# A change to a kernel

A Trainium2 kernel in Tile. Each change is traced through the code before it is run; then its result is given, and at the end why.

## The inputs

From the reference program:

~~~python
D_MODEL = 1024
BATCH = 1
SEQ = 1024
DEPTH = 2
N_MIXERS = 2
N_DIFF = (DEPTH + 1) // 2
N_GLA = DEPTH // 2
DIFF_HEADS = 8
DIFF_HEAD_DIM = 64
DIFF_V_DIM = 2 * DIFF_HEAD_DIM
DIFF_WIDTH = DIFF_HEADS * 2 * DIFF_HEAD_DIM
ROPE_THETA = 10000.0
Q_BLOCK = 128
LAMBDA_INIT_STD = 0.1
GLA_HEADS = 4
GLA_KEY_DIM = D_MODEL // 2
GLA_VAL_DIM = D_MODEL
GLA_DK = GLA_KEY_DIM // GLA_HEADS
GLA_DV = GLA_VAL_DIM // GLA_HEADS
GLA_GATE_RANK = 16
GLA_GATE_TEMP = 16.0
GLA_CHUNK = 64
D_FF = 2816
CONV_WIDTH = 3
NORM_EPS = 1e-6
kernel_name = 'hybrid_diffattn_gla_convffn'
_drawn_inputs = setup_inputs
def setup_inputs(seed: int = 0) -> dict:
    key = jax.random.key(seed)
    ks = jax.random.split(key, 20)
    f32 = jnp.float32
    def w(k, shape, fan_in):
        return jax.random.normal(k, shape, f32) * (fan_in ** -0.5)
    def gain(k, shape):
        return 1.0 + 0.01 * jax.random.normal(k, shape, f32)
    return {
        'x': jax.random.normal(ks[0], (BATCH, SEQ, D_MODEL), f32),
        'norm_mix': gain(ks[1], (DEPTH, D_MODEL)),
        'norm_ffn': gain(ks[2], (DEPTH, D_MODEL)),
        'norm_final': gain(ks[3], (D_MODEL,)),
        'diff_w_qkv': w(ks[4], (N_DIFF, D_MODEL, 3 * DIFF_WIDTH), D_MODEL),
        'diff_w_o': w(ks[5], (N_DIFF, DIFF_WIDTH, D_MODEL), DIFF_WIDTH),
        'diff_lambda': LAMBDA_INIT_STD * jax.random.normal(ks[6], (N_DIFF, 4, DIFF_HEAD_DIM), f32),
        'diff_subln': gain(ks[7], (N_DIFF, DIFF_V_DIM)),
        'gla_w_in': w(ks[8], (N_GLA, D_MODEL, 2 * GLA_KEY_DIM + 2 * GLA_VAL_DIM), D_MODEL),
        'gla_w_a1': w(ks[9], (N_GLA, D_MODEL, GLA_GATE_RANK), D_MODEL),
        'gla_w_a2': w(ks[10], (N_GLA, GLA_GATE_RANK, GLA_KEY_DIM), GLA_GATE_RANK),
        'gla_b_a': 0.1 * jax.random.normal(ks[11], (N_GLA, GLA_KEY_DIM), f32),
        'gla_norm': gain(ks[12], (N_GLA, GLA_DV)),
        'gla_w_o': w(ks[13], (N_GLA, GLA_VAL_DIM, D_MODEL), GLA_VAL_DIM),
        'ffn_w_up': w(ks[14], (DEPTH, D_MODEL, 2 * D_FF), D_MODEL),
        'ffn_conv_w': w(ks[15], (DEPTH, CONV_WIDTH, 2 * D_FF), CONV_WIDTH),
        'ffn_conv_b': 0.01 * jax.random.normal(ks[16], (DEPTH, 2 * D_FF), f32),
        'ffn_w_down': w(ks[17], (DEPTH, D_FF, D_MODEL), D_FF),
    }
def setup_inputs(seed=0):
    import zlib
    import numpy as np
    out = dict(_drawn_inputs(seed))
    spreads = {}
    factors = {'norm_mix': 3.114,
     'norm_ffn': 5.679,
     'norm_final': 35.906,
     'diff_subln': 5.497,
     'gla_norm': 64.0,
     'ffn_conv_b': 5.743,
     'gla_b_a': 2.875}
    for name, (base, spread) in spreads.items():
        noise = np.random.default_rng([zlib.crc32(name.encode()), seed]).standard_normal(out[name].shape)
        drawn = base * np.exp(spread * noise) if base else spread * noise
        out[name] = __import__('jax').numpy.asarray(drawn.astype(out[name].dtype))
    for name, factor in factors.items():
        out[name] = (out[name] * factor).astype(out[name].dtype)
    return out
~~~

## The kernel

This version passes the check below.

~~~python
import math
from contextlib import ExitStack
import numpy as np
import concourse.bass as bass
import concourse.tile as tile
from concourse import mybir
from concourse._compat import with_exitstack
F32 = mybir.dt.float32
F32R = mybir.dt.float32r
I32 = mybir.dt.int32
AF = mybir.ActivationFunctionType
ALU = mybir.AluOpType
PSUM = bass.MemoryType.PSUM
DRAM = bass.MemoryType.DRAM
P = 128
D = 1024
T = 1024
NT = T // P
KT = D // P
EPS = 1e-6
HEADS = 8
ROPE_THETA = 10000.0
LAMBDA_INIT = 0.8 - 0.6 * math.exp(-0.3 * 0)
NEG = -1.0e30
GH = 4
DK = 128
DV = 256
CH = 128
NCH = T // CH
LEVELS = (64, 32, 16, 8, 4, 2, 1)
FF = 2816
NF = FF // P
GROUP = 2
LAST = 4
ON_POOL = ()
UNITS = (0, 1, 0, 1, 1, 1, 1, 1)
UNITS_FIRST = (0, 0, 1, 1, 1, 1, 1, 1)
@with_exitstack
def trunk(ctx, tc, x, norm_mix, norm_ffn, norm_final, wqk, wv, w_o, lam_in, subln,
          gqk, gv, gr, ga1, ga2, gba, gnorm, g_o, wup, conv, wdn,
          cos_t, sin_t, causal, lvl_mask, ident_in, out):
    nc = tc.nc
    const = ctx.enter_context(tc.tile_pool(name="const", bufs=1))
    wpool = ctx.enter_context(tc.tile_pool(name="wpool", bufs=2))
    small = ctx.enter_context(tc.tile_pool(name="small", bufs=4))
    slots = ctx.enter_context(tc.tile_pool(name="slots", bufs=1))
    psb = ctx.enter_context(tc.tile_pool(name="psb", bufs=2, space=PSUM))
    psm = ctx.enter_context(tc.tile_pool(name="psm", bufs=4, space=PSUM))
    dram = ctx.enter_context(tc.tile_pool(name="dram", bufs=1, space=DRAM))
    ident = const.tile([P, P], F32, name="ident")
    ones_f = const.tile([P, P], F32, name="ones_f")
    nc.vector.memset(ones_f, 1.0)
    ones = const.tile([P, P], F32R, name="ones")
    nc.vector.tensor_copy(ones, ones_f)
    mhalf = const.tile([P, 1], F32, name="mhalf")
    nc.vector.memset(mhalf, -0.5)
    XH = const.tile([P, NT, KT, P], F32R, name="XH")
    XL = const.tile([P, NT, KT, P], F32R, name="XL")
    o_scr = dram.tile([2 * HEADS, P, T], F32, name="o_scr")
    h_scr = dram.tile([NT, P, D], F32, name="h_scr")
    def f32(ap):
        return ap.bitcast(F32)
    def slot(i, name, dt=F32, shape=None):
        return slots.tile(shape or [P, 1024], dt, name=name, tag=f"s{i}")
    class Ring:
        def __init__(self, ids, dt=F32):
            self.ids, self.n, self.dt = ids, 0, dt
        def __call__(self, name, shape=None, dt=None):
            i = self.ids[self.n % len(self.ids)]
            self.n += 1
            return slot(i, name, dt or self.dt, shape)
    def mm_ps(name):
        return psm.tile([P, 512], F32, name=name, tag="mm")
    def big_ps(name):
        return psb.tile([P, 1024], F32, name=name, tag="big")
    last_load = []
    def staged(src):
        st = wpool.tile([P, 1024], F32, name="st", tag="st", bufs=3)
        last_load.append(nc.sync.dma_start(st, src))
        return st
    order, loaded = [], []
    def prefetch(eng_lo=None):
        while len(loaded) < 2 and order:
            s = order.pop(0)
            loaded.append((s, split_w(s, eng_lo)))
    def load_w(src, eng_lo=None):
        prefetch(eng_lo)
        s, w = loaded.pop(0)
        assert str(s) == str(src), (s, src)
        return w
    def split_w(src, eng_lo=None):
        st = staged(src)
        hi, lo = (wpool.tile([P, 1024], F32R, name="w" + z, tag="w" + z, bufs=2) for z in "hl")
        nc.scalar.copy(hi, st)
        (eng_lo or nc.gpsimd).tensor_tensor(lo, st, f32(hi), op=ALU.subtract)
        return hi, lo
    def load_split(src, ih, il, name, eng_lo=None):
        st = staged(src)
        h, lo = slot(ih, name + "h", F32R), slot(il, name + "l", F32R)
        nc.scalar.copy(h, st)
        (eng_lo or nc.gpsimd).tensor_tensor(lo, st, f32(h), op=ALU.subtract)
        return h, lo
    def mm3(ps, ah, al, bh, bl, first, last):
        nc.tensor.matmul(ps, lhsT=ah, rhs=bh, start=first, stop=False)
        nc.tensor.matmul(ps, lhsT=ah, rhs=bl, start=False, stop=False)
        nc.tensor.matmul(ps, lhsT=al, rhs=bh, start=False, stop=last)
    def project_T(ps, w, hf):
        wh, wl = (z.rearrange("p (k c) -> p k c", k=KT) for z in w)
        pv = ps.rearrange("p (a b) -> p a b", a=4)
        tt = slice(4 * hf, 4 * hf + 4)
        for k in range(KT):
            mm3(pv, wh[:, k, :], wl[:, k, :], XH[:, tt, k, :], XL[:, tt, k, :],
                k == 0, k == KT - 1)
    def project_tok(ps, w2, t):
        for k in range(KT):
            wh, wl = (z.rearrange("p (k c) -> p k c", k=4) for z in w2[k // 4])
            mm3(ps, XH[:, t, k, :], XL[:, t, k, :], wh[:, k % 4, :], wl[:, k % 4, :],
                k == 0, k == KT - 1)
    def half(hf):
        return slice(512 * hf, 512 * hf + 512)
    def load_gain(src):
        return staged(src.broadcast_to([P, D]))
    def norm_scale(src, hn, gain, eng=None):
        ss = small.tile([P, 1], F32, name="ss")
        nc.scalar.activation(hn, src, AF.Square, accum_out=ss)
        ms = small.tile([P, 1], F32, name="ms")
        nc.vector.tensor_scalar(ms, ss, 1.0 / D, EPS, op0=ALU.mult, op1=ALU.add)
        rs = small.tile([P, 1], F32, name="rs")
        nc.gpsimd.tensor_tensor(rs, ms, mhalf, op=ALU.pow)
        (eng or nc.vector).scalar_tensor_tensor(hn, src, rs, gain, op0=ALU.mult, op1=ALU.mult)
        return hn
    def norm_to_X(hn, t):
        for g in range(2):
            pt = mm_ps("pt")
            for j in range(4):
                k = 4 * g + j
                nc.tensor.transpose(pt[:, j * P:(j + 1) * P], hn[:, k * P:(k + 1) * P], ident)
            pv = pt.rearrange("p (a b) -> p a b", a=4)
            dst = (slice(None), t, slice(4 * g, 4 * g + 4), slice(None))
            nc.scalar.copy(XH[dst], pv)
            nc.vector.tensor_tensor(XL[dst], pv, f32(XH[dst]), op=ALU.subtract)
    waiting = []
    def flush(lag=0):
        while len(waiting) > lag:
            norm_to_X(*waiting.pop(0))
    def split_rows(src, i):
        hl = slot(i, "hl", F32R, [P, 2, 512])
        nc.vector.tensor_copy(hl[:, 0, :], src)
        nc.vector.tensor_tensor(hl[:, 1, :], src, f32(hl[:, 0, :]), op=ALU.subtract)
        return hl
    def rstd_rows(hl, y, tmp, n):
        ss = mm_ps("ssp")
        nc.tensor.matmul(ss, lhsT=ones, rhs=hl[:, 0, :], start=True, stop=False)
        nc.tensor.matmul(ss, lhsT=ones, rhs=hl[:, 1, :], start=False, stop=True)
        nc.vector.tensor_scalar(tmp, ss, 1.0 / n, EPS, op0=ALU.mult, op1=ALU.add)
        nc.scalar.activation(y, tmp, AF.Ln)
        nc.scalar.activation(y, y, AF.Exp, scale=-0.5)
        nc.vector.scalar_tensor_tensor(tmp, tmp, -0.5, y, op0=ALU.mult, op1=ALU.mult)
        nc.vector.tensor_tensor(tmp, tmp, y, op=ALU.mult)
        nc.vector.scalar_tensor_tensor(y, tmp, 1.5, y, op0=ALU.add, op1=ALU.mult)
    def accumulate_tile(res, t, pairs, res_src=None):
        old = res[t]
        if old is None:
            old = res[t] = slot(RES[1][t], f"res{t}")
            nc.sync.dma_start(old, res_src(t))
        for dh in range(2):
            ps = mm_ps("pacc")
            for n, ((gh, gl), (wh, wl)) in enumerate(pairs):
                tok = slice(t * P, (t + 1) * P)
                mm3(ps, gh[:, tok], gl[:, tok], wh[:, half(dh)], wl[:, half(dh)],
                    n == 0, n == len(pairs) - 1)
            nc.vector.tensor_tensor(res[t][:, half(dh)], ps, old[:, half(dh)], op=ALU.add)
    RES = ((0, 1, 2, 3, 20, 21, 4, 5), (0, 1, 18, 3, 4, 5, 19, 20))
    HN = ([15, 22], [15, 16])
    G_SLOTS = ({0: (8, 9), 1: (10, 12), 2: (22, 25), 3: (11, 24), 4: (8, 9), 5: (10, 12), 6: (13, 26), 7: (6, 7)},
               {0: (8, 9), 1: (26, 10), 2: (2, 21), 3: (12, 13), 4: (8, 9), 5: (26, 10), 6: (24, 25), 7: (22, 23)})
    W_SLOTS = ({2: (14, 15), 3: (16, 17), 4: (18, 19), 5: (23, 14)},
               {2: (14, 15), 3: (16, 17), 4: (6, 7), 5: (11, 14)})
    class OutProjection:
        def __init__(self, layer, w_out, base, res_src):
            self.layer = layer
            self.hn, self.slots, self.w_slots = Ring(HN[layer]), G_SLOTS[layer], W_SLOTS[layer]
            self.w_out, self.base, self.res_src = w_out, base, res_src
            self.res, self.g, self.pairs = [None] * NT, {}, {}
        def put(self, k, cols, y):
            if k not in self.g:
                ih, il = self.slots[k]
                self.g[k] = slot(ih, "gh", F32R), slot(il, "gl", F32R)
            gh, gl = self.g[k]
            nc.scalar.copy(gh[:, cols], y)
            nc.vector.tensor_tensor(gl[:, cols], y, f32(gh[:, cols]), op=ALU.subtract)
        def prepare(self, ks):
            for k in ks:
                g = self.g.get(k) or load_split(o_scr[self.base + k], *self.slots[k], "g", nc.vector)
                w = load_split(self.w_out[k], *self.w_slots[k], "w", nc.vector if k % 2 else None) if k in self.w_slots else load_w(self.w_out[k])
                self.pairs[k] = g, w
        def first_units(self):
            def begin():
                with tc.issue_after(last_load[-1].ins):
                    for t in range(NT) if self.base == 0 else (0, 1, 3, 4, 5):
                        self.res[t] = slot(RES[self.layer][t], f"res{t}")
                        nc.sync.dma_start(self.res[t], self.res_src(t))
                self.prepare((0, 1))
            return ([begin]
                    + [lambda t=t: accumulate_tile(self.res, t, [self.pairs[0], self.pairs[1]], self.res_src)
                       for t in (range(NT) if self.base == 0 else (0, 1, 4, 5, 3, 2, 6, 7))])
        def rest(self, gain_src):
            self.prepare((2, 3))
            for t in range(NT):
                accumulate_tile(self.res, t, [self.pairs[2], self.pairs[3]])
            self.prepare((4, 6, 7, 5))
            gain = load_gain(gain_src)
            for t in range(NT):
                accumulate_tile(self.res, t, [self.pairs[k] for k in (4, 6, 7, 5)])
                flush(1)
                waiting.append((norm_scale(self.res[t], self.hn("hn"), gain), t))
    def ffn(layer, res, gain_src, after):
        cv = const.tile([P, 2 * NF, 4], F32, name="cv", tag="cv")
        nc.sync.dma_start(cv, conv[layer])
        u_ring = Ring(([25, 11, 24], [2, 6, 7])[layer])
        rest = [i for i in range(27) if i not in u_ring.ids and i not in RES[layer]]
        gh_ring, gl_ring, wd_ring = Ring(rest[:4], F32R), Ring(rest[4:8], F32R), Ring(rest[8:])
        def up_tile(f, u):
            w = load_w(wup[layer, f])
            ps = big_ps("ps_u")
            for hf in range(2):
                project_T(ps[:, half(hf)], w, hf)
                flush()
            nc.scalar.activation(u, ps, AF.Identity, bias=cv[:, f, 3:4], scale=cv[:, f, 2:3])
            nc.vector.scalar_tensor_tensor(u[:, 1:], ps[:, :T - 1], cv[:, f, 1:2], u[:, 1:],
                                           op0=ALU.mult, op1=ALU.add)
            nc.vector.scalar_tensor_tensor(u[:, 2:], ps[:, :T - 2], cv[:, f, 0:1], u[:, 2:],
                                           op0=ALU.mult, op1=ALU.add)
        def gated(f):
            a, b = u_ring("a"), u_ring("b")
            up_tile(f, a)
            up_tile(NF + f, b)
            nc.scalar.activation(a, a, AF.Silu)
            nc.vector.tensor_tensor(a, a, b, op=ALU.mult)
            gh, gl = gh_ring("gh"), gl_ring("gl")
            nc.scalar.copy(gh, a)
            nc.gpsimd.tensor_tensor(gl, a, f32(gh), op=ALU.subtract)
            w = load_split(wdn[layer, f], *(wd_ring.ids[(wd_ring.n + i) % 8] for i in range(2)), "wd")
            wd_ring.n += 2
            return (gh, gl), w
        ready, left = [], NF
        for f in range(NF):
            ready.append(gated(f))
            if len(ready) == GROUP + 1 and left > LAST:
                for t in range(NT):
                    accumulate_tile(res, t, ready[:GROUP])
                ready = ready[GROUP:]
                left -= GROUP
        gain = load_gain(gain_src)
        for t in range(NT):
            accumulate_tile(res, t, ready)
            flush(1)
            after(t, norm_scale(res[t], u_ring("hn"), gain))
    temps = Ring([8, 10])
    def rope_stack_units(h, st, parts=False):
        roped, vt = [temps("qr"), temps("kr")], temps("vt")
        sh = slot(12, "sh")
        QL = slot(9 + 2 * (h % 2), "ql", F32R)
        QH = [slot(4 * (h % 2) + m, f"qh{m}", F32R) for m in range(2)]
        KS = [slot(4 * (h % 2) + 2 + m, f"ks{m}", F32R) for m in range(2)]
        vh, vl = (slot(18 + i, "v" + "hl"[i], F32R) for i in range(2))
        st[h] = QH, QL, KS, vh, vl
        W = {}
        lo, up = slice(0, 64), slice(64, 128)
        def rope(s, hf):
            ps = mm_ps("psq")
            project_T(ps, W[s], hf)
            cols = half(hf)
            nc.vector.stream_shuffle(sh[:, cols], ps, [(i + 16) % 32 for i in range(32)])
            r = roped[s][:, cols]
            nc.vector.tensor_tensor(r, ps, st["cos"][:, cols], op=ALU.mult)
            nc.gpsimd.tensor_tensor(sh[:, cols], sh[:, cols], st["sin"][:, cols], op=ALU.mult)
            nc.gpsimd.tensor_tensor(r, r, sh[:, cols], op=ALU.add)
        def dma(dst, src):
            nc.sync.dma_start(f32(dst), f32(src))
        def stack_q():
            nc.scalar.copy(QH[0], roped[0])
            nc.gpsimd.tensor_tensor(QL, roped[0], f32(QH[0]), op=ALU.subtract)
            dma(QH[1][up], QH[0][up])
            dma(QH[1][lo], QH[0][up])
            dma(QH[0][up], QH[0][lo])
        def stack_k():
            kl = slot(12, "kl", F32R)
            nc.scalar.copy(KS[0], roped[1])
            nc.gpsimd.tensor_tensor(kl, roped[1], f32(KS[0]), op=ALU.subtract)
            dma(KS[1][up], KS[0][up])
            dma(KS[1][lo], kl[up])
            dma(KS[0][up], kl[lo])
        def value(hf):
            ps = mm_ps("psv")
            project_T(ps, W[2], hf)
            nc.scalar.copy(vt[:, half(hf)], ps)
        def value_T():
            for g in range(2):
                ps = mm_ps("psw")
                for j in range(4):
                    nc.tensor.transpose(ps[:, j * P:(j + 1) * P], vt[:, (4 * g + j) * P:(4 * g + j + 1) * P], ident)
                nc.scalar.copy(vh[:, half(g)], ps)
                nc.vector.tensor_tensor(vl[:, half(g)], ps, f32(vh[:, half(g)]), op=ALU.subtract)
        def load(s):
            W[s] = load_w((wqk[2 * h], wqk[2 * h + 1], wv[h])[s], nc.vector if h == 0 else None)
        if parts:
            return load, rope, stack_q, stack_k, value, value_T
        return [lambda: (load(0), rope(0, 0)), lambda: rope(0, 1),
                lambda: (load(1), rope(1, 0), stack_q()), lambda: rope(1, 1),
                lambda: (load(2), value(0), stack_k()), lambda: value(1), value_T]
    def attention_consts(st):
        nc.scalar.preload_act_table_set("natural_log_exp_and_others")
        for name, i, src in (("cos", 20, cos_t), ("sin", 21, sin_t), ("mask", 22, causal)):
            st[name] = slot(i, name)
            nc.sync.dma_start(st[name], src)
        sub = const.tile([P, 1], F32, name="sub")
        nc.sync.dma_start(sub, subln)
        nc.vector.tensor_scalar(sub, sub, 1.0 - LAMBDA_INIT, None, op0=ALU.mult)
        lv = slot(23, "lv")[:, :256].rearrange("p (a b) -> p a b", a=4)
        nc.sync.dma_start(lv, lam_in.broadcast_to([P, 256]).rearrange("p (a b) -> p a b", a=4))
        lp = slot(24, "lp")[:, :64]
        ls = const.tile([P, 2], F32, name="ls")
        lam = const.tile([P, 1], F32, name="lam")
        for i in range(2):
            nc.vector.tensor_tensor(lp, lv[:, 2 * i, :], lv[:, 2 * i + 1, :], op=ALU.mult)
            nc.vector.tensor_reduce(ls[:, i:i + 1], lp, axis=mybir.AxisListType.X, op=ALU.add)
        nc.scalar.activation(ls, ls, AF.Exp)
        nc.vector.tensor_tensor(lam, ls[:, 0:1], ls[:, 1:2], op=ALU.subtract)
        nc.vector.tensor_scalar(lam, lam, LAMBDA_INIT, None, op0=ALU.add)
        st["sub"], st["lam"] = sub, lam
    def attention(st, proj, value_T):
        p1_ring, p2_ring = Ring([23, 24]), Ring([25])
        a_ring = Ring([14, 15, 16, 17], F32R)
        def scores(h, i):
            w = (i + 1) * P
            QH, QL, KS, _, _ = st[h]
            qt = slice(i * P, (i + 1) * P)
            rc = small.tile([P, 2], F32, name="rc")
            sums = small.tile([P, 2], F32, name="sums")
            p = []
            for m in range(2):
                rows = slice(64 * m, 64 * m + 64)
                s_ps = big_ps("s_ps")
                if w == 640:
                    s_ps = s_ps[:, 256:]
                for c, n in ((0, w),) if w <= 512 else ((0, 256), (256, 384)) if w == 640 else ((0, 512), (512, w - 512)):
                    nc.tensor.matmul(s_ps[:, c:c + n], lhsT=QH[m][:, qt], rhs=KS[m][:, c:c + n],
                                     start=True, stop=False)
                    nc.tensor.matmul(s_ps[:, c:c + n], lhsT=QL[rows, qt], rhs=KS[m][rows, c:c + n],
                                     start=False, stop=True)
                pm = (p1_ring, p2_ring)[m](f"p{m}")
                nmax = small.tile([P, 1], F32, name="nmax")
                nc.vector.tensor_tensor_reduce(
                    out=pm[:, :w], in0=s_ps[:, :w], in1=st["mask"][:, T - w:], scale=-0.125,
                    scalar=3.0e38, op0=ALU.add, op1=ALU.min, accum_out=nmax)
                nc.scalar.activation(pm[:, :w], pm[:, :w], AF.Exp, bias=nmax, scale=-1.0,
                                     accum_out=sums[:, m:m + 1])
                p.append(pm)
            nc.vector.reciprocal(rc, sums)
            p1, p2 = p
            nc.gpsimd.tensor_scalar(p2[:, :w], p2[:, :w], rc[:, 1:2], st["lam"], op0=ALU.mult, op1=ALU.mult)
            nc.vector.scalar_tensor_tensor(p1[:, :w], p1[:, :w], rc[:, 0:1], p2[:, :w],
                                           op0=ALU.mult, op1=ALU.subtract)
            return p1
        aT = {}
        def transposes(h, i, a):
            g, b = divmod(i, 2)
            if b == 0:
                aT[h, g] = [[a_ring("a" + z, [P, 4, 256]) for z in "hl"] for _ in range(g // 2 + 1)]
            for j0 in range(0, i + 1, 4):
                n = min(4, i + 1 - j0)
                pt = mm_ps("pta")
                for j in range(j0, j0 + n):
                    nc.tensor.transpose(pt[:, (j - j0) * P:(j - j0 + 1) * P], a[:, j * P:(j + 1) * P], ident)
                pv = pt.rearrange("p (a b) -> p a b", a=4)[:, :n, :]
                ah, al = (z[:, :n, b * P:(b + 1) * P] for z in aT[h, g][j0 // 4])
                nc.scalar.copy(ah, pv)
                nc.vector.tensor_tensor(al, pv, f32(ah), op=ALU.subtract)
        oT = {}
        def values(h, g):
            if g % 2 == 0:
                oT[h] = mm_ps("oT")
            o = oT[h][:, (g % 2) * 256:(g % 2) * 256 + 256]
            vh, vl = st[h][3:]
            nj = 2 * g + 2
            for j in range(nj):
                ah, al = aT[h, g][j // 4]
                q0 = P if j == nj - 1 else 0
                js = slice(j * P, (j + 1) * P)
                mm3(o[:, q0:], vh[:, js], vl[:, js], ah[:, j % 4, q0:], al[:, j % 4, q0:],
                    j == 0, j == nj - 1)
            if g % 2 == 1:
                finish(h, g // 2)
        def finish(h, hf):
            o = oT[h]
            a = slot(13, "sq", F32, [P, 2, 512])
            nc.scalar.activation(a[:, 0, :], o, AF.Square)
            on = slot(27, "on", F32, [P, 512])
            nc.scalar.mul(on, o, st["sub"])
            hl = split_rows(a[:, 0, :], 26)
            def rest():
                y = a[:, 1, :]
                rstd_rows(hl, y, a[:, 0, :], P)
                nc.vector.tensor_tensor(y, on, y, op=ALU.mult)
                if h == HEADS - 1:
                    proj.put(h, half(hf), y)
                else:
                    nc.sync.dma_start(o_scr[h, :, half(hf)], y)
            later.append(rest)
        pend, later = [], []
        def drain():
            while pend:
                h, i, a = pend.pop(0)
                transposes(h, i, a)
                if i % 2 == 1:
                    values(h, i // 2)
        for h in range(HEADS):
            units = rope_stack_units(h + 1, st) if h + 1 < HEADS else proj.first_units()
            next_v = units.pop() if h + 1 < HEADS else None
            for i in range(NT):
                a = scores(h, i)
                for _ in range((UNITS if h else UNITS_FIRST)[i] if h + 1 < HEADS else 1):
                    if units:
                        units.pop(0)()
                while later:
                    later.pop(0)()
                drain()
                if i == 0 and value_T is not None:
                    value_T()
                pend.append((h, i, a))
            if h + 1 == HEADS:
                drain()
            for u in units:
                u()
                while later:
                    later.pop(0)()
            value_T = next_v
    def gla(proj):
        masks = slot(23, "masks", I32, [P, len(LEVELS), P])
        st0 = wpool.tile([P, 1024], F32, name="st", tag="st", bufs=3).bitcast(I32)
        mv = st0[:, :len(LEVELS) * P].rearrange("p (a b) -> p a b", a=len(LEVELS))
        nc.sync.dma_start(mv, lvl_mask)
        nc.gpsimd.tensor_copy(masks, mv)
        gn = const.tile([P, 2], F32, name="gn")
        nc.sync.dma_start(gn, gnorm)
        ba = const.tile([P, GH], F32, name="ba")
        nc.sync.dma_start(ba, gba)
        a2s = wpool.tile([P, 1024], F32, name="st", tag="st", bufs=3)[:, :GH * DK]
        for i in range(P // 16):
            nc.sync.dma_start(a2s[16 * i:16 * i + 16], ga2)
        a2 = slot(25, "a2", F32R)[:, :GH * DK]
        nc.vector.tensor_copy(a2, a2s)
        nc.vector.tensor_tensor(a2[64:128], a2s[64:128], f32(a2[64:128]), op=ALU.subtract)
        z1 = slot(22, "z1", F32R)
        q, k, b, vs, sr, fac = {}, {}, {}, {}, {}, {}
        d_ring = Ring([8, 9, 10, 11])
        def gates():
            st = wpool.tile([P, 1024], F32, name="st", tag="st", bufs=3)
            a1f = st[:, :KT * 16].rearrange("p (k c) -> p k c", k=KT)
            nc.sync.dma_start(a1f, ga1)
            a1 = wpool.tile([P, 1024], F32R, name="wh", tag="wh", bufs=2).rearrange("p (k c) -> p k c", k=KT)
            av = a1.rearrange("p k (n z c) -> p k n z c", n=4, z=2)
            for n in range(4):
                nc.vector.tensor_copy(av[:, :, n, 0], a1f)
                nc.vector.tensor_tensor(av[:, :, n, 1], a1f, f32(av[:, :, n, 0]), op=ALU.subtract)
            for hf in range(2):
                ps = mm_ps("psz")
                pv = ps.rearrange("p (a b) -> p a b", a=4)
                tt = slice(4 * hf, 4 * hf + 4)
                for kk in range(KT):
                    nc.tensor.matmul(pv, lhsT=a1[:, kk, :], rhs=XH[:, tt, kk, :], start=kk == 0, stop=False)
                    nc.tensor.matmul(pv, lhsT=a1[:, kk, :], rhs=XL[:, tt, kk, :], start=False, stop=kk == KT - 1)
                z = z1[:, half(hf)]
                nc.scalar.copy(z, ps)
                for n in (32, 96):
                    nc.vector.tensor_tensor(z[n:n + 32], ps[n:n + 32], f32(z[n:n + 32]), op=ALU.subtract)
        def qk_units(hd):
            q[hd], k[hd] = slot(2 * (hd % 2), "q"), slot(2 * (hd % 2) + 1, "k")
            W = {}
            def unit(s, hf):
                if hf == 0:
                    W[s] = load_w(gqk[2 * hd + s])
                ps = mm_ps("psq")
                project_T(ps, W[s], hf)
                if s == 0:
                    nc.scalar.mul(q[hd][:, half(hf)], ps, DK ** -0.5)
                else:
                    nc.scalar.copy(k[hd][:, half(hf)], ps)
                flush()
            return [lambda s=s, hf=hf: unit(s, hf) for s in range(2) for hf in range(2)]
        def r_units(hd):
            sr[hd] = [slot(6 + e, "r") for e in range(2)]
            W = {}
            def unit(e, hf):
                if hf == 0:
                    W[e] = load_w(gr[2 * hd + e])
                ps = mm_ps("psr")
                project_T(ps, W[e], hf)
                last = nc.scalar.activation(sr[hd][e][:, half(hf)], ps, AF.Silu)
                if e == 1 and hf == 1:
                    with tc.issue_after(getattr(last, "ins", last)):
                        nc.scalar.preload_act_table_set("natural_log_exp_and_others")
            return [lambda e=e, hf=hf: unit(e, hf) for e in range(2) for hf in range(2)]
        def v_units(hd):
            vs[hd] = [[slot(14 + 2 * i + hf, "v" + "hl"[i], F32R, [P, 4, DV]) for hf in range(2)] for i in range(2)]
            W = []
            def unit(t):
                if t == 0:
                    W.extend(load_w(gv[2 * hd + i]) for i in range(2))
                ps = mm_ps("psv")
                project_tok(ps[:, :DV], W, t)
                vh, vl = (z[t // 4][:, t % 4, :] for z in vs[hd])
                nc.scalar.copy(vh, ps[:, :DV])
                nc.vector.tensor_tensor(vl, ps[:, :DV], f32(vh), op=ALU.subtract)
            return [lambda t=t: unit(t) for t in range(NT)]
        def decay(hd):
            b[hd] = slot(4 + hd % 2, "b")
            bb, e = b[hd], slot(12, "e")
            for hf in range(2):
                ps = mm_ps("psg")
                nc.tensor.matmul(ps, lhsT=a2[:, hd * DK:(hd + 1) * DK], rhs=z1[:, half(hf)], start=True, stop=True)
                nc.scalar.activation(e[:, half(hf)], ps, AF.Abs, bias=ba[:, hd:hd + 1])
                nc.vector.tensor_scalar(bb[:, half(hf)], ps, ba[:, hd:hd + 1], 0.0, op0=ALU.add, op1=ALU.min)
            nc.scalar.activation(e, e, AF.Exp, scale=-1.0)
            nc.scalar.activation(e, e, AF.Ln, bias=1.0)
            nc.gpsimd.tensor_tensor(e, bb, e, op=ALU.subtract)
            for c in range(0, T, CH):
                nc.vector.tensor_tensor_scan(bb[:, c:c + CH], ones_f, e[:, c:c + CH], 0.0,
                                             op0=ALU.mult, op1=ALU.add)
        def chunk(z, c):
            return z[:, c * P:(c + 1) * P]
        def level_units(hd):
            acc = slot(24, "acc")
            av = acc.rearrange("p (c i) -> p c i", c=NCH)
            qq, kk, bb = q[hd], k[hd], b[hd]
            def diagonal():
                ps = big_ps("psl")
                for c in range(NCH):
                    nc.tensor.matmul(chunk(ps, c), lhsT=chunk(kk, c), rhs=chunk(qq, c), start=True, stop=True)
                nc.vector.tensor_tensor(av, ps.rearrange("p (c i) -> p c i", c=NCH),
                                        ident[:, None, :].broadcast_to([P, NCH, P]), op=ALU.mult)
            def prepare(m):
                d = d_ring("d")
                def blocks(z):
                    return z.rearrange("p (n w) -> p n w", w=2 * m)
                bv, dv = blocks(bb), blocks(d)
                mid = bv[:, :, m - 1:m].broadcast_to([P, T // (2 * m), m])
                nc.vector.tensor_tensor(dv[:, :, :m], mid, bv[:, :, :m], op=ALU.subtract)
                nc.vector.tensor_tensor(dv[:, :, m:], bv[:, :, m:], mid, op=ALU.subtract)
                nc.scalar.activation(d, d, AF.Exp, scale=1.0 / 16)
                nc.gpsimd.tensor_tensor(dv[:, :, :m], dv[:, :, :m], blocks(kk)[:, :, :m], op=ALU.mult)
                nc.vector.tensor_tensor(dv[:, :, m:], dv[:, :, m:], blocks(qq)[:, :, m:], op=ALU.mult)
                return d
            def put(n, d):
                ps = big_ps("psl")
                pv, dv = (z.rearrange("p (c i) -> p c i", c=NCH) for z in (ps, d))
                ks, qs = slice(0, P - LEVELS[n]), slice(LEVELS[n], P)
                if n > 2:
                    ks = qs = slice(0, P)
                for c in range(NCH):
                    nc.tensor.matmul(pv[ks, c, qs], lhsT=dv[:, c, ks], rhs=dv[:, c, qs], start=True, stop=True)
                if n == 0:
                    nc.vector.tensor_copy(av[ks, :, qs], pv[ks, :, qs])
                else:
                    nc.vector.copy_predicated(av[ks, :, qs], masks[ks, n:n + 1, qs].broadcast_to([ks.stop, NCH, P - qs.start]),
                                              pv[ks, :, qs])
            return av, diagonal, prepare, put
        def across(hd):
            bv = b[hd].rearrange("p (c w) -> p c w", c=NCH)
            tot = bv[:, :, CH - 1:CH]
            fac[hd] = small.tile([P, NCH, 1], F32, name="fac", tag="fac", bufs=2)
            nc.scalar.activation(fac[hd], tot, AF.Exp, scale=1.0 / 16)
            kd, qd = d_ring("kd"), d_ring("qd")
            kv = kd.rearrange("p (c w) -> p c w", c=NCH)
            nc.vector.tensor_tensor(kv, tot.broadcast_to([P, NCH, CH]), bv, op=ALU.subtract)
            nc.scalar.activation(kd, kd, AF.Exp, scale=1.0 / 16)
            nc.scalar.activation(qd, b[hd], AF.Exp, scale=1.0 / 16)
            nc.gpsimd.tensor_tensor(k[hd], kd, k[hd], op=ALU.mult)
            nc.vector.tensor_tensor(q[hd], qd, q[hd], op=ALU.mult)
        def inside(hd, av):
            EH, EL = (slot(18 + i, "e" + "hl"[i], F32R, [P, 4, 2, P]) for i in range(2))
            O = slot(20, "odd", F32R, [P, 2, 4, P])
            for src, hi, lo in ((av[:, 0::2, :], EH[:, :, 0, :], EL[:, :, 0, :]),
                                (av[:, 1::2, :], O[:, 0], O[:, 1])):
                nc.scalar.copy(hi, src)
                nc.gpsimd.tensor_tensor(lo, src, f32(hi), op=ALU.subtract)
            return EH, EL, O
        def cross(hd, A):
            EH, EL, _ = A
            ps = mm_ps("psx")
            for B in range(4):
                nc.tensor.matmul(ps[:, B * P:(B + 1) * P], lhsT=chunk(k[hd], 2 * B), rhs=chunk(q[hd], 2 * B + 1),
                                 start=True, stop=True)
            pv = ps.rearrange("p (c i) -> p c i", c=4)
            nc.scalar.copy(EH[:, :, 1, :], pv)
            nc.vector.tensor_tensor(EL[:, :, 1, :], pv, f32(EH[:, :, 1, :]), op=ALU.subtract)
            for z, own, other in ((k[hd], 0, 1), (q[hd], 1, 0)):
                zv = z.rearrange("p (n c w) -> p n c w", n=4, c=2)[:, :, own, :]
                f = fac[hd].rearrange("p (n c) w -> p n c w", c=2)[:, :, other, :]
                nc.vector.tensor_tensor(zv, zv, f.broadcast_to([P, 4, P]), op=ALU.mult)
        def key_T(hd):
            kT = [d_ring("kt", None, F32R) for _ in range(2)]
            for c0, n in ((0, 4), (4, 2)):
                ps = mm_ps("psk")
                for c in range(n):
                    nc.tensor.transpose(chunk(ps, c), chunk(k[hd], c0 + c), ident)
                cols = slice(c0 * P, (c0 + n) * P)
                nc.scalar.copy(kT[0][:, cols], ps[:, :n * P])
                nc.vector.tensor_tensor(kT[1][:, cols], ps[:, :n * P], f32(kT[0][:, cols]), op=ALU.subtract)
            return kT
        def state(hd, B, kT, S):
            ps = mm_ps("pss")
            vh, vl = vs[hd]
            for i in range(2):
                c = 2 * B + i
                mm3(ps[:, :DV], chunk(kT[0], c), chunk(kT[1], c), vh[c // 4][:, c % 4, :], vl[c // 4][:, c % 4, :],
                    i == 0, i == 1)
            if B == 0:
                nc.vector.tensor_copy(S[:, 0, :], ps[:, :DV])
            else:
                f = small.tile([P, 1], F32, name="f")
                nc.vector.tensor_tensor(f, fac[hd][:, 2 * B, :], fac[hd][:, 2 * B + 1, :], op=ALU.mult)
                nc.vector.scalar_tensor_tensor(S[:, B, :], S[:, B - 1, :], f, ps[:, :DV], op0=ALU.mult, op1=ALU.add)
        def outputs(hd, hf, A, S):
            EH, EL, O = A
            vh, vl = vs[hd]
            o = big_ps("og")
            for e in range(2):
                es = slice(e * P, (e + 1) * P)
                for B in (2 * hf, 2 * hf + 1):
                    c = 512 * e + (B % 2) * 256
                    ov = o[:, c:c + 256]
                    v = [(z[B // 2][:, (2 * B) % 4, es], z[B // 2][:, (2 * B) % 4 + 1, es]) for z in (vh, vl)]
                    mm3(ov.rearrange("p (c i) -> p c i", c=2), v[0][0], v[1][0], EH[:, B], EL[:, B], True, False)
                    mm3(ov[:, P:], v[0][1], v[1][1], O[:, 0, B, :], O[:, 1, B, :], False, B == 0)
                    if B:
                        nc.tensor.matmul(ov, lhsT=S[:, B - 1, es], rhs=q[hd][:, B * 256:B * 256 + 256],
                                         start=False, stop=True)
            return o
        def finish(hd, hf, o):
            a = slot(11 if hd == GH - 1 and hf else 12, "sq", F32, [P, 2, 512])
            nc.scalar.activation(a, o.rearrange("p (e i) -> p e i", e=2), AF.Square)
            for e in range(2):
                r = sr[hd][e][:, half(hf)]
                nc.vector.scalar_tensor_tensor(r, o[:, half(e)], gn[:, e:e + 1], r, op0=ALU.mult, op1=ALU.mult)
            nc.gpsimd.tensor_tensor(a[:, 0, :], a[:, 0, :], a[:, 1, :], op=ALU.add)
            hl = split_rows(a[:, 0, :], 13)
            return lambda: normed(hd, hf, a, hl)
        def normed(hd, hf, a, hl):
            y = a[:, 1, :]
            rstd_rows(hl, y, a[:, 0, :], DV)
            for e in range(2):
                r = sr[hd][e][:, half(hf)]
                nc.vector.tensor_tensor(r, r, y, op=ALU.mult)
                if hd == GH - 1:
                    proj.put(2 * hd + e, half(hf), r)
                else:
                    nc.sync.dma_start(o_scr[HEADS + 2 * hd + e, :, half(hf)], r)
        def run(units, n=1):
            for _ in range(n):
                if units:
                    units.pop(0)()
        for u in qk_units(0):
            u()
        nc.scalar.preload_act_table_set("natural_log_exp_and_others")
        nxt = v_units(0)
        gates()
        run(nxt, 2)
        decay(0)
        for hd in range(GH):
            vu = nxt
            av, diagonal, prepare, put = level_units(hd)
            diagonal()
            ds = []
            for n, m in enumerate(LEVELS):
                ds.append(prepare(m))
                if n >= 1:
                    put(n - 1, ds[n - 1])
                run(vu)
            put(len(LEVELS) - 1, ds[-1])
            run(vu, NT)
            last = hd == GH - 1
            nxt = r_units(hd) + (proj.first_units() if last else qk_units(hd + 1))
            across(hd)
            A = inside(hd, av)
            run(nxt)
            cross(hd, A)
            run(nxt)
            kT = key_T(hd)
            S = slot(21, "S", F32, [P, 3, DV])
            for B in range(3):
                if B < 2:
                    run(nxt)
                state(hd, B, kT, S)
            if not last:
                decay(hd + 1)
            run(nxt, 2)
            rest = finish(hd, 0, outputs(hd, 0, A, S))
            run(nxt, 2)
            rest()
            rest = finish(hd, 1, outputs(hd, 1, A, S))
            run(nxt, 1)
            if not last:
                nxt = v_units(hd + 1)
                run(nxt, 2)
            else:
                run(nxt, 3)
            rest()
            if last:
                run(nxt, NT)
    for h in range(HEADS):
        order += [wqk[2 * h], wqk[2 * h + 1], wv[h]]
    for layer, w_out in enumerate((w_o, g_o)):
        order += [w_out[k] for k in (0, 1, 6, 7)] + [wup[layer, f + n] for f in range(NF) for n in (0, NF)]
        if layer == 0:
            order += [gqk[0], gqk[1]]
            for hd in range(GH):
                order += [gv[2 * hd], gv[2 * hd + 1]]
                order += [gr[2 * hd], gr[2 * hd + 1]]
                order += [gqk[2 * hd + 2], gqk[2 * hd + 3]] if hd + 1 < GH else []
    st = {}
    x_ring, h_ring = Ring([14, 15, 16, 17, 0, 1, 2, 3]), Ring([4, 5, 6, 7])
    xts = []
    for t in range(NT):
        xts.append(x_ring("xt"))
        nc.sync.dma_start(xts[t], x[t * P:(t + 1) * P, :])
        if t == 0:
            nc.sync.dma_start(ident, ident_in)
            gain = load_gain(norm_mix[0:1, :])
        if t == 3:
            prefetch(nc.vector)
    attention_consts(st)
    load, rope, stack_q, stack_k, value, value_T = rope_stack_units(0, st, True)
    for t in range(NT):
        norm_to_X(norm_scale(xts[t], h_ring("hn0"), gain, nc.gpsimd if t in ON_POOL else None), t)
        if t == 3:
            load(0)
            rope(0, 0)
        if t == 5:
            load(1)
            rope(1, 0)
    rope(0, 1)
    rope(1, 1)
    stack_q()
    load(2)
    value(0)
    stack_k()
    value(1)
    proj = OutProjection(0, w_o, 0, lambda t: x[t * P:(t + 1) * P, :])
    attention(st, proj, value_T)
    proj.rest(norm_ffn[0:1, :])
    def keep(t, hn):
        nc.sync.dma_start(h_scr[t], proj.res[t])
        waiting.append((hn, t))
    ffn(0, proj.res, norm_mix[1:2, :], keep)
    proj2 = OutProjection(1, g_o, HEADS, lambda t: h_scr[t])
    gla(proj2)
    proj2.rest(norm_ffn[1:2, :])
    ffn(1, proj2.res, norm_final, lambda t, hn: nc.sync.dma_start(out[t * P:(t + 1) * P, :], hn))
def _constants():
    f4 = np.float32
    pos = np.arange(64)
    quad, r = pos // 32, pos % 32
    freq = 16 * quad + r % 16
    inv = (1.0 / (ROPE_THETA ** (np.arange(0, 64, 2, dtype=np.float64) / 64))).astype(f4)
    ang = (np.arange(T, dtype=f4)[None, :] * inv[freq][:, None]).astype(np.float64)
    sign = np.where(r < 16, -1.0, 1.0)[:, None]
    cos = np.tile(np.cos(ang), (2, 1)).astype(f4)
    sin = np.tile(np.sin(ang) * sign, (2, 1)).astype(f4)
    causal = np.zeros((P, T), f4)
    causal[:, T - P:] = np.where(np.arange(P)[None, :] <= np.arange(P)[:, None], 0.0, NEG)
    j, i = np.arange(P)[:, None], np.arange(P)[None, :]
    masks = np.zeros((P, len(LEVELS), P), np.int32)
    for n, m in enumerate(LEVELS):
        masks[:, n, :] = (j // (2 * m) == i // (2 * m)) & (j % (2 * m) < m) & (i % (2 * m) >= m)
    return cos, sin, causal, masks, np.eye(P, dtype=f4)
def _stationary(w):
    n = w.shape[1] // P
    return np.ascontiguousarray(w.reshape(KT, P, n, P).transpose(2, 1, 0, 3)).reshape(n, P, KT * P)
def _moving(w):
    n = w.shape[1] // 256
    return np.ascontiguousarray(w.reshape(2, 4, P, n, 256).transpose(3, 0, 2, 1, 4)).reshape(2 * n, P, 1024)
def _rope_order():
    pos = np.arange(64)
    quad, r = pos // 32, pos % 32
    one = np.where(r < 16, 16 * quad + r, 32 + 16 * quad + r - 16)
    return np.concatenate([one, 64 + one])
def _layout(a):
    order = _rope_order()
    wq = a["diff_w_qkv"][0]
    qk = _stationary(wq[:, :2048]).reshape(2, HEADS, P, KT, P)[..., order]
    qk = np.ascontiguousarray(qk.transpose(1, 0, 2, 3, 4)).reshape(2 * HEADS, P, 1024)
    wi = a["gla_w_in"][0]
    gqk = _stationary(wi[:, :1024]).reshape(2, GH, P, 1024)
    gqk = np.ascontiguousarray(gqk.transpose(1, 0, 2, 3)).reshape(2 * GH, P, 1024)
    cw = np.concatenate([a["ffn_conv_w"], a["ffn_conv_b"][:, None, :]], axis=1)
    cw = cw.reshape(2, 4, 2 * NF, P).transpose(0, 3, 2, 1)
    cos, sin, causal, masks, eye = _constants()
    return {
        "x": a["x"][0], "norm_mix": a["norm_mix"], "norm_ffn": a["norm_ffn"],
        "norm_final": a["norm_final"][None, :],
        "wqk": qk, "wv": _stationary(wq[:, 2048:]),
        "w_o": a["diff_w_o"][0].reshape(HEADS, P, D),
        "lam": a["diff_lambda"].reshape(1, 256),
        "subln": a["diff_subln"].reshape(P, 1),
        "gqk": gqk, "gv": _moving(wi[:, 1024:2048]), "gr": _stationary(wi[:, 2048:]),
        "ga1": a["gla_w_a1"][0].reshape(KT, P, 16).transpose(1, 0, 2),
        "ga2": a["gla_w_a2"][0], "gba": a["gla_b_a"].reshape(GH, DK).T,
        "gnorm": a["gla_norm"].reshape(2, P).T,
        "g_o": a["gla_w_o"][0].reshape(HEADS, P, D),
        "wup": np.stack([_stationary(w) for w in a["ffn_w_up"]]),
        "conv": cw, "wdn": a["ffn_w_down"].reshape(2, NF, P, D),
        "cos": cos, "sin": sin, "causal": causal, "masks": masks, "eye": eye,
    }
def kernel(**inputs):
    import concourse.bacc as _bacc
    from concourse.bass_utils import run_bass_kernel_spmd as _run
    nc = _bacc.Bacc("TRN2", target_bir_lowering=False, num_devices=1)
    arrays, args = {}, []
    for name, a in _layout({k: np.asarray(v) for k, v in inputs.items()}).items():
        a = np.ascontiguousarray(a)
        arrays[f"in_{name}_dram"] = a
        args.append(nc.dram_tensor(f"in_{name}_dram", a.shape, mybir.dt.from_np(a.dtype), kind="ExternalInput").ap())
    args.append(nc.dram_tensor("out_0_dram", (T, D), F32, kind="ExternalOutput").ap())
    with tile.TileContext(nc, schedule_with_timeline_sim=True) as tc:
        trunk(tc, *args)
    r = _run(nc, [arrays], core_ids=[0])
    return r.results[0]["out_0_dram"].reshape(1, T, D)
~~~

## The check

Each version is built for the chip and then run in the instruction-level simulator with its race detector on. The run must end, and the outputs must be finite and agree with the reference within bounds. A version can fail by a data race, a semaphore race, a deadlock, NaN or inf, wrong values, a read of memory that it has not written, or a refusal by the build. The simulator fills memory that was never written with NaN and refuses most reads of bytes that still belong to an earlier tile. Tile gives a tile its slot at its first write; tiles of one tag take their slots in the order in which the code first writes them, while other ready work may be reordered; a deadlock over slots is found when the kernel is built.

## Change 1, to the kernel above

~~~diff
--- before.py
+++ after.py
@@ -171,7 +171,7 @@
                     n == 0, n == len(pairs) - 1)
             nc.vector.tensor_tensor(res[t][:, half(dh)], ps, old[:, half(dh)], op=ALU.add)
     RES = ((0, 1, 2, 3, 20, 21, 4, 5), (0, 1, 18, 3, 4, 5, 19, 20))
-    HN = ([15, 22], [15, 16])
+    HN = ([15, 22], [15, 16, 11])
     G_SLOTS = ({0: (8, 9), 1: (10, 12), 2: (22, 25), 3: (11, 24), 4: (8, 9), 5: (10, 12), 6: (13, 26), 7: (6, 7)},
                {0: (8, 9), 1: (26, 10), 2: (2, 21), 3: (12, 13), 4: (8, 9), 5: (26, 10), 6: (24, 25), 7: (22, 23)})
     W_SLOTS = ({2: (14, 15), 3: (16, 17), 4: (18, 19), 5: (23, 14)},
~~~

### Trace

1. The diff has one hunk. `HN[1]` goes from `[15, 16]` to `[15, 16, 11]`. It feeds `self.hn = Ring(HN[layer])` of `proj2` (layer 1), so it touches tags s15, s16 and s11 of pool `slots` (bufs=1). Tiles keep shape [P, 1024] F32. No PSUM shape, index or explicit semaphore changes, and `HN[0]` is as before.

2. Where is the ring drawn? Only in `rest`: `waiting.append((norm_scale(self.res[t], self.hn("hn"), gain), t))`. By hand for layer 1: t=0 gets 15, t=1 gets 16, t=2 gets 11, t=3 gets 15, t=4 gets 16, t=5 gets 11, t=6 gets 15, t=7 gets 16.

3. Who holds 15 and 16 at that time? `W_SLOTS[1]` gives pair 2 (14, 15) and pair 3 (16, 17). The last reads of both are in the first loop of `rest`, `accumulate_tile(self.res, t, [self.pairs[2], self.pairs[3]])`, which ends before the second loop. The t=0 and t=1 takes therefore wait only on earlier work, and close.

4. Who holds 11? Earlier users are `d_ring` and the last `sq` in `gla`, `slot(11 if hd == GH - 1 and hf else 12, ...)`. Both are traced before `rest`. Then `self.prepare((4, 6, 7, 5))` runs. For k=5, `W_SLOTS[1][5]` is (11, 14), so `load_split(self.w_out[5], 11, 14, "w", nc.vector)` writes the high half of the weight into s11 by `nc.scalar.copy(h, st)`. This tile is live when the second loop begins.

5. How long is it live? `accumulate_tile(self.res, t, [self.pairs[k] for k in (4, 6, 7, 5)])` reads `wh[:, half(dh)]` of pair 5 for every t from 0 to 7 and both halves. Its last reader is a matmul of t=7, dh=1. With bufs=1, the next tile of tag s11 gets its slot only after that reader.

6. The loop by hand. t=0: accumulate 0, nothing flushed, append 0. t=1: accumulate 1, nothing flushed, append 1. t=2: accumulate 2, flush transposes hn 0, then `nc.scalar.activation(hn, src, AF.Square, accum_out=ss)` first-writes hn 2 in s11. That write must wait for accumulates 3 to 7.

7. Could the scheduler simply run accumulates 3 to 7 ahead of that write? Accumulates 3 and 4 do not read hn 2. Their `pacc` tiles come in the mm tag before any tile that needs hn 2: at t=3 the flush handles hn 1, and accumulate 4 precedes the flush of hn 2. So these can proceed. For its slot s15, tile hn 3 needs the transposes of hn 0, which are available, but its Square also first-writes an `ss` tile and so stays behind the Square of t=2.

8. At t=4, `flush(1)` calls `norm_to_X(hn2, 2)`. It takes `pt = mm_ps("pt")` and its first write is `nc.tensor.transpose(pt[...], hn[...], ident)`, which needs hn 2. The next mm tiles are the second `pt` and then the two `pacc` tiles of t=5. Tag mm has bufs=4, so the question is whether free buffers let `pacc` of t=5 pass a pending `pt`. Tiles of one tag are first written in code order, so `pacc` for t=5 cannot be first-written before this `pt`, however many banks are free.

9. The chain closes: hn 2 waits for the release of the pair 5 weight in s11; the release waits for the matmuls of t=5, 6 and 7; those wait for `pacc` tiles behind `pt` in tag mm; `pt` waits for hn 2. No other engine can break it.

10. Could it instead be a silent overwrite? The weight tile's release depends on all its accessors, later-traced ones included, so hn 2 is never placed over live weights. Wrong values and stale reads are thus not reached.

11. Layer 0 for comparison: `HN[0]` is 15 and 22, while the second-loop weights sit in (18, 19), (23, 14) and the wpool tags. `G_SLOTS[0]` for 4, 6, 7 and 5 uses 8, 9, 13, 26, 6, 7, 10 and 12. None meets 15 or 22, so layer 0 is unaffected. Space does not grow, since s11 already exists with 4 KiB per partition.

12. Weighing: one fault, certain on every schedule, is the slot cycle through s11 and the mm tag in `proj2.rest` between t=2 and t=5. The forecast is a deadlock, most likely found while the kernel is built.

Verdict before the run: it deadlocks (chance of passing: 3 in 100).

### Result

The version deadlocked.

~~~text
DeadlockException: Deadlock detected!
Tile wh_13614 (needed by I-13616, InstTensorCopy from kernel.py::94) is waiting for a slot of tag 'wh' (without tag= or offset=, a tile's tag is its name) of pool 'wpool' (bufs=2); all of that tag's slots are held by wh_13198, wh_13608.
Tile st_14094 (needed by I-14095, InstDMACopy from kernel.py::79) is waiting for a slot of tag 'st' (without tag= or offset=, a tile's tag is its name) of pool 'wpool' (bufs=3); all of that tag's slots are held by st_13612, st_13630, st_14008.
Tile hn_13746 (needed by I-13748, InstActivation from kernel.py::125) is waiting for a slot of tag 's11' of pool 'slots' (bufs=1); all of that tag's slots are held by wh_13626.
If the tiles on a line above must be live at the same time, raise bufs= for their tag or give some of them another tag.
  line 826, in kernel: with tile.TileContext(nc, schedule_with_timeline_sim=True) as tc:
~~~

## Trying a fix

Step 9 found it, with steps 4 to 8 supplying the links: `hn_13746`, the t=2 tile, waits for tag `s11`, held by pair 5's `wh_13626`. The lines for `wh_13614` and `st_14094` are most likely followers of that cycle. A third tag idle throughout the second loop is needed.

~~~diff
--- before.py
+++ after.py
@@ -172,5 +172,5 @@
             nc.vector.tensor_tensor(res[t][:, half(dh)], ps, old[:, half(dh)], op=ALU.add)
     RES = ((0, 1, 2, 3, 20, 21, 4, 5), (0, 1, 18, 3, 4, 5, 19, 20))
-    HN = ([15, 22], [15, 16, 11])
+    HN = ([15, 22], [15, 16, 17])
     G_SLOTS = ({0: (8, 9), 1: (10, 12), 2: (22, 25), 3: (11, 24), 4: (8, 9), 5: (10, 12), 6: (13, 26), 7: (6, 7)},
                {0: (8, 9), 1: (26, 10), 2: (2, 21), 3: (12, 13), 4: (8, 9), 5: (26, 10), 6: (24, 25), 7: (22, 23)})
~~~

In layer 1, s17 holds only pair 3's low weight half, last read in the first loop of `rest`; residuals and pairs 4, 6, 7 and 5 avoid it. It takes hn 2 and hn 5, whose transposes are traced by t=7, before `ffn` takes s16 and s17 for its first `wd` weights. Tiles 6 and 7 remain in s15 and s16. No space is added; the remaining risk is an unforeseen scheduling cycle, and it looks small. Chance of passing: 96 in 100.

The patched version passed the check.

The run confirms that s17 clears the deadlock; it does not test s17 against other tags, and the patched version was not run on a chip. The patch cures the fault for the check and keeps the third hn slot, giving up only the choice of s11. By the code, s12 would also serve. One correction: "In layer 1, s17 holds only pair 3's low weight half" is false, since `v_units` in `gla` and the `wd` weights use s17 too.

## Why change 1 failed

The deciding rule is the slot rule: with `bufs=1` for a tag, a tile waits for the last access, read or write, of the tag's earlier tile, and that access must not depend on the waiting tile. Here the dependence comes through tag mm, whose tiles are first written in code order. The message prints only the s11 link; the mm link follows from the code and that rule. Before the change, s15 and s16 held weights last read in the first loop of `rest`, and later hn tiles there waited only for an earlier hn's transposes.

On a chip. The build stops while the instructions are being ordered, so no program exists and nothing reaches a chip.

The trace in hindsight. The forecast was right. Steps 4 to 6 decided it, and steps 7 to 9 rightly ask whether the later products could run ahead before they close the cycle. The result settles the s11 link and that the build finds the deadlock. The patched version, with s17 in place of s11, passed, so a ring of three is not itself the fault. The trace left out the stalled `wh` and `st` tags of `wpool`, which the message also lists; these are likely effects of the same stall. Step 4's earlier users of 11 are not a full list, as `u_ring` of the first `ffn` uses it too, but that does not matter here.

To carry over. When a slot id is added to a ring over tags of a `bufs=1` pool, list every tile with that tag that is live through the loop, and check whether its last reader must come after work that needs the new tile, shared PSUM tag order included.
